# A change to a kernel

A Trainium2 kernel in Tile for eight cores. Each change is traced through the code before it is run; then its result is given, and at the end why.

## The inputs

From the reference program:

~~~python
D_MODEL = 1024
BATCH = 1
SEQ = 512
DEPTH = 1
GLA_HEADS = 4
GLA_DK_HEAD = 64
GLA_DV_HEAD = 128
GLA_DK = GLA_HEADS * GLA_DK_HEAD
GLA_DV = GLA_HEADS * GLA_DV_HEAD
GLA_GATE_RANK = 16
GLA_GATE_TAU = 16.0
GLA_CHUNK = 64
SWA_Q_HEADS = 8
SWA_KV_HEADS = 2
SWA_HEAD_DIM = 64
SWA_WINDOW = 128
SWA_BLOCK = 128
SWA_Q_DIM = SWA_Q_HEADS * SWA_HEAD_DIM
SWA_KV_DIM = SWA_KV_HEADS * SWA_HEAD_DIM
POOL_GROUPS = 4
POOL_GROUP_DIM = 128
POOL_DIM = POOL_GROUPS * POOL_GROUP_DIM
POOL_WINDOWS = (2, 4, 8, 16)
N_BRANCHES = 3
D_FF = 2816
CONV_WIDTH = 3
RMS_EPS = 1e-6
SPLIT_SIZES = (GLA_DK, GLA_DK, GLA_DV, GLA_GATE_RANK, GLA_DV,
               SWA_Q_DIM, SWA_KV_DIM, SWA_KV_DIM,
               POOL_DIM,
               N_BRANCHES * D_MODEL)
N_IN = sum(SPLIT_SIZES)
SPLIT_POINTS = tuple(int(v) for v in np.cumsum(SPLIT_SIZES)[:-1])
kernel_name = "hybrid_gla_swa_pool_gated_convffn"
_drawn_inputs = setup_float32
def setup_float32(seed: int = 0) -> dict:
    key = jax.random.key(0)
    ks = jax.random.split(key, 20)
    L = DEPTH
    def nrm(k, shape, scale):
        return jax.random.normal(k, shape, jnp.float32) * scale
    return {
        "x": nrm(ks[0], (BATCH, SEQ, D_MODEL), 1.0),
        "norm_mix_pre": 1.0 + nrm(ks[1], (L, D_MODEL), 0.05),
        "norm_mix_post": 1.0 + nrm(ks[2], (L, D_MODEL), 0.05),
        "norm_ffn_pre": 1.0 + nrm(ks[3], (L, D_MODEL), 0.05),
        "norm_ffn_post": 1.0 + nrm(ks[4], (L, D_MODEL), 0.05),
        "w_in": nrm(ks[5], (L, D_MODEL, N_IN), D_MODEL ** -0.5),
        "gla_w_gate_up": nrm(ks[6], (L, GLA_GATE_RANK, GLA_DK), GLA_GATE_RANK ** -0.5),
        "gla_b_gate": nrm(ks[7], (L, GLA_DK), 0.1),
        "gla_norm": 1.0 + nrm(ks[8], (L, GLA_DV), 0.05),
        "swa_sinks": nrm(ks[9], (L, SWA_Q_HEADS), 0.5),
        "pool_w": nrm(ks[10], (L, POOL_GROUPS, POOL_GROUP_DIM, POOL_GROUP_DIM), POOL_GROUP_DIM ** -0.5),
        "pool_scale": 1.0 + nrm(ks[11], (L, POOL_DIM), 0.05),
        "w_branch_gla": nrm(ks[12], (L, GLA_DV, D_MODEL), GLA_DV ** -0.5),
        "w_branch_swa": nrm(ks[13], (L, SWA_Q_DIM, D_MODEL), SWA_Q_DIM ** -0.5),
        "w_branch_pool": nrm(ks[14], (L, POOL_DIM, D_MODEL), POOL_DIM ** -0.5),
        "w_out": nrm(ks[15], (L, D_MODEL, D_MODEL), D_MODEL ** -0.5),
        "ffn_w_up": nrm(ks[16], (L, D_MODEL, 2 * D_FF), D_MODEL ** -0.5),
        "ffn_conv_w": nrm(ks[17], (L, CONV_WIDTH, 2 * D_FF), CONV_WIDTH ** -0.5),
        "ffn_conv_b": nrm(ks[18], (L, 2 * D_FF), 0.01),
        "ffn_w_down": nrm(ks[19], (L, D_FF, D_MODEL), D_FF ** -0.5),
    }
def setup_float32(seed=0):
    import zlib
    import numpy as np
    out = dict(_drawn_inputs(seed))
    spreads = {}
    factors = {'gla_b_gate': 2.819, 'swa_sinks': 6.667, 'ffn_conv_b': 6.866}
    for name, (base, spread) in spreads.items():
        noise = np.random.default_rng([zlib.crc32(name.encode()), seed]).standard_normal(out[name].shape)
        drawn = base * np.exp(spread * noise) if base else spread * noise
        out[name] = __import__('jax').numpy.asarray(drawn.astype(out[name].dtype))
    for name, factor in factors.items():
        out[name] = (out[name] * factor).astype(out[name].dtype)
    return out
def setup_inputs():
    return {k: jnp.asarray(v).astype(jnp.bfloat16) for k, v in setup_float32(0).items()}
~~~

## The kernel

This version passes the check below.

~~~python
from contextlib import ExitStack
import numpy as np
import ml_dtypes
import concourse.bass as bass
from concourse import mybir
BF = mybir.dt.bfloat16
F32 = mybir.dt.float32
ACT = mybir.ActivationFunctionType
ALU = mybir.AluOpType
AX = mybir.AxisListType
NPBF = ml_dtypes.bfloat16
G8 = [list(range(8))]
EPS = 1e-6
CLAMP = float(np.exp(40.0))
NEG = -1e30
def input_shard_spec():
    h = ("core_b", "hbm")
    return {
        "gla_w_gate_up": (None, None, h),
        "gla_b_gate": (None, h),
        "gla_norm": (None, h),
        "swa_sinks": (None, h),
        "pool_w": (None, h, None, None),
        "pool_scale": (None, h),
        "ffn_w_down": (None, ("core_a", "core_b", "hbm"), None),
    }
def early_table():
    i = np.arange(128)
    tri = (i[:, None] <= i[None, :]) / 16.0
    bmask = (i[:, None] // 32 == np.arange(4)[None, :]) * 1.0
    return np.concatenate([tri, bmask], 1).astype(NPBF)
def late_table():
    i = np.arange(128)
    comb = (i[:, None] // 4 == i[None, :] // 4) / 1024.0
    sel = np.zeros((128, 196))
    sel[i, 67 + 4 * (i % 16)] = 1.0
    sel2 = np.zeros((128, 2, 132))
    for p in range(64):
        sel2[p, p // 32, 3 + 4 * (p % 32)] = 1.0
    return np.concatenate([comb, sel, sel2.reshape(128, 264)], 1).astype(NPBF)
def core_table():
    tabs = []
    i = np.arange(128)
    for pid in range(8):
        a, g = pid // 4, pid % 4
        w = (2, 4, 8, 16)[g]
        tp, t = i[:, None], i[None, :]
        mats = []
        for blk in range(2):
            tg = t + 128 * (2 * a + blk)
            cnt = np.minimum(tg + 1, w)
            D = ((tp <= t) & (t - tp < w)) / cnt - (tp == t)
            P = ((t + 128 - tp) < w) / cnt * (0.0 if (2 * a + blk) == 0 else 1.0)
            mats += [P, D]
        tabs.append(np.concatenate(mats, 1))
    return np.concatenate(tabs, 0).astype(NPBF)
def flag_table():
    return np.repeat(np.where(np.arange(8) >= 4, 0.0, -1e30), 128).reshape(1024, 1).astype(np.float32)
def kernel(tc, ins, outs):
    nc = tc.nc
    V, S, T, P, SY = nc.vector, nc.scalar, nc.tensor, nc.gpsimd, nc.sync
    x, out = ins["x"][0], outs[0][0]
    wiv = ins["w_in"][0].rearrange("(k p) n -> p k n", p=128)
    id_d = nc.inline_tensor(np.eye(128).astype(NPBF), "id_d")
    cst_d = nc.inline_tensor(early_table(), "cst_d")
    late_d = nc.inline_tensor(late_table(), "late_d")
    core_d = nc.inline_tensor(core_table(), "core_d")
    flag_d = nc.inline_tensor(flag_table(), "flag_d")
    with tc.sbuf_pool(name="sb", bufs=1) as sb, tc.psum_pool(name="pp", bufs=8) as pp, tc.manual_schedule(), ExitStack() as stack:
        def st(name, shape, dt=BF):
            return sb.tile(shape, dt, name=name)
        def ps(shape, dt=F32):
            sz = 512 if dt == F32 else 1024
            t = pp.tile([128, sz], dt, name="bank")
            n = int(np.prod(shape[1:]))
            v = t[:shape[0], 0:n]
            if len(shape) == 3:
                v = v.rearrange("p (a b) -> p a b", a=shape[1])
            elif len(shape) == 4:
                v = v.rearrange("p (a b c) -> p a b c", a=shape[1], b=shape[2])
            return v
        dst = [st(f"dst{i}", [128, 8, 32]) for i in range(3)]
        gts = [st(f"gts{i}", [128, 8, 64]) for i in range(3)]
        hg = [[st(f"hg{i}{j}", [128, 8, 4, 32]) for j in range(2)] if i == 0 else [st("hg1", [128, 8, 8, 32])] for i in range(2)]
        frec = [st(f"frec{i}", [128, 1024]) for i in range(4)]
        yall = [st(f"yall{i}", [128, 8, 256]) for i in range(2)]
        shared = [t[:] for t in (*dst, *gts, *hg[0], *hg[1], *frec, *yall)]
        cc = stack.enter_context(tc.collective(replica_groups=G8, shared_outs=shared, sems=17))
        sems = iter(cc.sems)
        def exchange(o, i, acq, **kw):
            r = next(sems)
            n = cc.remote_dma_broadcast_einops(o, i, remote_sem=r, **kw)
            cc.wait_inc(r, n, acquire=[acq])
            return cc.last_trigger
        ident_t = st("ident_t", [128, 128])
        S.dma_start(out=ident_t[:], in_=id_d[:, :])
        ident = ident_t[:]
        S.preload_act_table_set("natural_log_exp_and_others")
        prm = st("prm", [26, 128])
        xt = [st(f"x{n}", [128, 1024]) for n in range(4)]
        for n in range(4):
            SY.dma_start(out=xt[n][:], in_=x[128 * n:128 * n + 128, :])
            if n == 0:
                SY.dma_start(out=prm[0:8, :], in_=ins["norm_mix_pre"][0].rearrange("(k p) -> k p", p=128))
        warm = st("warm", [128, 512])
        V.memset(warm[:], 0.0)
        epsc = st("epsc", [128, 1], F32)
        V.memset(epsc[:], EPS)
        onec = st("onec", [128, 1], F32)
        V.memset(onec[:], 1.0)
        lnq = st("lnq", [128, 1], F32)
        V.memset(lnq[:], float(np.log(0.125)))
        ln2 = st("ln2", [128, 1], F32)
        V.memset(ln2[:], float(np.log(2.0)))
        lnh = st("lnh", [128, 1], F32)
        V.memset(lnh[:], float(np.log(0.5)))
        on16 = st("on16", [128, 128])
        V.memset(on16[:], 1.0 / 16)
        onesd = st("onesd", [128, 128])
        V.memset(onesd[:], 1.0 / 1024)
        lowb = st("lowb", [128, 4, 32])
        V.memset(lowb[:], 0.0)
        V.memset(lowb[:, :, 16:17], 1.0)
        ek = st("ek", [128, 4, 128], F32)
        V.memset(ek[:], 0.0)
        qTz = st("qTz", [128, 2, 2, 128])
        V.memset(qTz[:], 0.0)
        qz = st("qz", [128, 2, 2, 128])
        V.memset(qz[:], 0.0)
        kh = st("kh", [128, 3, 2, 64])
        V.memset(kh[:, 2, 0, :], 0.0)
        us = st("us", [128, 2, 3, 514])
        V.memset(us[:, :, :, 0:2], 0.0)
        wr = st("wr", [128, 64])
        P.memset(wr[:], 0.0)
        nhalf = st("nhalf", [128, 1], F32)
        P.memset(nhalf[:], -0.5)
        pid = nc.partition_id()
        pa = pid // 4
        ph = pid % 4
        kv = (pid // 2) % 2
        flag = st("flag", [128, 1], F32)
        msk = st("msk", [128, 2, 2, 128])
        sink = st("sink", [128, 2], F32)
        nsink = st("nsink", [128, 2], F32)
        wg = st("wg", [128, 8, 400])
        SY.dma_start(out=wg[:, :, 192:208], in_=wiv[:, :, 1024:1040])
        SY.dma_start(out=wg[:, :, 0:64], in_=wiv[:, :, bass.ds(ph * 64 + 256, 64)])
        SY.dma_start(out=wg[:, :, 64:192], in_=wiv[:, :, bass.ds(ph * 128 + 512, 128)])
        cst = st("cst", [128, 132])
        SY.dma_start(out=cst[:], in_=cst_d[:, :])
        tri, bmask = cst[:, 0:128], cst[:, 128:132]
        SY.dma_start(out=wg[:, :, 208:272], in_=wiv[:, :, bass.ds(ph * 64, 64)])
        SY.dma_start(out=wg[:, :, 272:400], in_=wiv[:, :, bass.ds(ph * 128 + 1040, 128)])
        SY.dma_start(out=flag[:], in_=flag_d[bass.ds(pid * 128, 128), :])
        for b in range(4):
            P.dma_start(out=wr[32 * b:32 * b + 16, :], in_=ins["gla_w_gate_up"][0])
        for b in range(4):
            P.dma_start(out=wr[32 * b + 16:32 * b + 17, :], in_=ins["gla_b_gate"][:, :])
        P.dma_start(out=sink[:], in_=ins["swa_sinks"][0].partition_broadcast(128))
        w2 = st("w2", [128, 8, 384])
        SY.dma_start(out=w2[:, :, 128:192], in_=wiv[:, :, bass.ds(kv * 64 + 2064, 64)])
        SY.dma_start(out=w2[:, :, 192:256], in_=wiv[:, :, bass.ds(kv * 64 + 2192, 64)])
        SY.dma_start(out=w2[:, :, 256:384], in_=wiv[:, :, bass.ds(ph * 128 + 2320, 128)])
        SY.dma_start(out=w2[:, :, 0:128], in_=wiv[:, :, bass.ds(ph * 128 + 1552, 128)])
        wgate = st("wgate", [128, 8, 384])
        for i in range(2):
            SY.dma_start(out=wgate[:, 4 * i:4 * i + 4], in_=wiv[:, 4 * i:4 * i + 4, bass.ds(pid * 384 + 2832, 384)])
        ctab = st("ctab", [128, 512])
        SY.dma_start(out=ctab[:], in_=core_d[bass.ds(pid * 128, 128), :])
        poolw = st("poolw", [128, 128])
        SY.dma_start(out=poolw[:], in_=ins["pool_w"][0, 0])
        xo = st("xo", [64, 1024])
        for a in range(2):
            SY.dma_start(out=xo[32 * a:32 * a + 32, :], in_=x[bass.ds(pid * 32 + 256 * a, 32), :])
        wb = []
        thr = []
        def after(load, first):
            tc.add_manual_dep(load.ins, first.ins.name, mybir.DependencyInfo(mybir.DependencyClass.Sync, mybir.DependencyReason.DATA), reason="queue depth")
        def load(o, i):
            thr.append(SY.dma_start(out=o, in_=i))
            n = 4 if len(thr) <= 12 else 3
            if len(thr) > n:
                after(thr[-1], thr[-1 - n])
        cwr = st("cwr", [8, 352])
        tiny = [dict(out=prm[8 + 8 * i:16 + 8 * i, :], in_=ins[nm][0].rearrange("(k p) -> k p", p=128)) for i, nm in enumerate(("norm_mix_post", "norm_ffn_pre"))]
        tiny += [dict(out=prm[24 + i:25 + i, :], in_=ins[nm][:, :]) for i, nm in enumerate(("gla_norm", "pool_scale"))]
        for i, v in enumerate([ins["ffn_conv_w"][0, j] for j in range(3)] + [ins["ffn_conv_b"][0]]):
            tiny.append(dict(out=cwr[2 * i:2 * i + 2, :], in_=v.rearrange("(h c) -> h c", h=2)[:, bass.ds(pid * 352, 352)]))
        for nm in ("w_branch_pool", "w_branch_gla", "w_branch_swa"):
            t = st(nm, [128, 4, 1024])
            for k in range(4):
                load(t[:, k, :], ins[nm][0, 128 * k:128 * k + 128, :])
                if tiny:
                    SY.dma_start(**tiny.pop(0))
            wb.append(t)
        wbp, wbg, wbs = wb
        wo = st("wo", [128, 8, 1024])
        for k in range(8):
            load(wo[:, k, :], ins["w_out"][0, 128 * k:128 * k + 128, :])
        def heat(n):
            o = ps([128, 512])
            for _ in range(n):
                T.matmul(o, warm[:, 0:128], warm[:], start=True, stop=True)
        heat(6)
        pt = ps([128, 8], BF)
        T.transpose(pt, prm[0:8, :], ident[0:8, 0:8])
        g_pre = st("g_pre", [128, 8], F32)
        V.tensor_copy(g_pre[:], pt)
        hT = st("hT", [128, 8, 512])
        ss0 = st("ss0", [128, 4], F32)
        rs0 = st("rs0", [128, 4], F32)
        junk = st("junk", [128, 1024])
        def xtr(n):
            p = ps([128, 8, 128], BF)
            for k in range(8):
                T.transpose(p[:, k, :], xt[n][:, 128 * k:128 * k + 128], ident)
            return p
        def evac(n, p):
            V.tensor_tensor(out=hT[:, :, 128 * n:128 * n + 128], in0=p, in1=g_pre[:].unsqueeze(2).to_broadcast([128, 8, 128]), op=ALU.mult)
        def rstd(lo, hi):
            S.activation(rs0[:, lo:hi], ss0[:, lo:hi], ACT.Ln, bias=epsc[:], scale=1.0 / 1024)
            S.activation(rs0[:, lo:hi], rs0[:, lo:hi], ACT.Exp, scale=-0.5)
        for n in range(3):
            p = xtr(n)
            if n < 2:
                heat(2)
            evac(n, p)
        pa3, pb3 = ps([128, 4, 128], BF), ps([128, 4, 128], BF)
        for k in range(8):
            T.transpose((pa3, pb3)[k // 4][:, k % 4, :], xt[3][:, 128 * k:128 * k + 128], ident)
        V.tensor_tensor(out=hT[:, 0:4, 384:512], in0=pa3, in1=g_pre[:, 0:4].unsqueeze(2).to_broadcast([128, 4, 128]), op=ALU.mult)
        for n in range(2):
            S.activation(junk[:], xt[n][:], ACT.Square, accum_out=ss0[:, n:n + 1])
        rstd(0, 2)
        for k in range(4):
            S.activation(hT[:, 4 + k, 384:512], pb3[:, k, :], ACT.Copy, scale=g_pre[:, 4 + k:5 + k])
        for n in range(2, 4):
            S.activation(junk[:], xt[n][:], ACT.Square, accum_out=ss0[:, n:n + 1])
        rstd(2, 4)
        hO = st("hO", [128, 8, 256])
        for i in range(2):
            V.tensor_copy(hO[:, :, 128 * i:128 * i + 128], hT[:, :, bass.ds(pa * 256 + 128 * i, 128)])
        bd = st("bd", [128, 4, 64])
        P.tensor_tensor(out=bd[:], in0=wr[:].unsqueeze(1).to_broadcast([128, 4, 64]), in1=bmask.unsqueeze(2).to_broadcast([128, 4, 64]), op=ALU.mult)
        rs0b = st("rs0b", [128, 4])
        P.tensor_copy(rs0b[:], rs0[:])
        P.tensor_scalar(out=nsink[:], in0=sink[:], scalar1=-1.0, scalar2=None, op0=ALU.mult)
        later = st("later", [128, 128])
        P.tensor_scalar(out=later[:], in0=tri, scalar1=16.0, scalar2=None, op0=ALU.mult)
        P.tensor_tensor(out=later[:], in0=later[:], in1=ident, op=ALU.subtract)
        P.tensor_scalar(out=msk[:, 0, 1], in0=later[:], scalar1=NEG, scalar2=None, op0=ALU.mult)
        P.tensor_scalar(out=msk[:, 1, 1], in0=later[:], scalar1=NEG, scalar2=None, op0=ALU.mult)
        P.tensor_scalar(out=msk[:, 1, 0], in0=later[:], scalar1=-NEG, scalar2=NEG, op0=ALU.mult, op1=ALU.add)
        P.tensor_scalar(out=msk[:, 0, 0], in0=msk[:, 1, 0], scalar1=flag[:], scalar2=None, op0=ALU.add)
        tris = st("tris", [128, 128])
        V.tensor_tensor(out=tris[:], in0=on16[:], in1=tri, op=ALU.subtract)
        lhs = [lambda k: hT[:, k, 0:128], lambda k: hT[:, k, 128:256], lambda k: hO[:, k, 0:128], lambda k: hO[:, k, 128:256]]
        def proj(b, w, lo, hi):
            o = ps([128, hi - lo])
            for k in range(8):
                T.matmul(o, lhs[b](k), w[:, k, lo:hi], start=k == 0, stop=k == 7)
            return o
        gz = hO[:].rearrange("p (i a) b -> p i (a b)", a=2)
        gsrc = st("gsrc", [128, 8, 3, 2, 32])
        gpos = [0]
        gps = []
        def fill(n):
            for _ in range(n):
                u = gpos[0]
                if u >= 24:
                    return
                i, k = u // 8, u % 8
                if k == 0:
                    gps.append(ps([128, 512]))
                T.matmul(gps[i], wgate[:, k, 128 * i:128 * i + 128], hT[:, k, :], start=k == 0, stop=k == 7)
                gpos[0] += 1
        rsb = st("rsb", [128, 4], F32)
        kvt = st("kvt", [128, 4, 192])
        qk = st("qk", [128, 2, 2, 64])
        rr = st("rr", [128, 2, 128])
        for h in range(2):
            o = ps([128, 2, 208])
            if h == 1:
                V.tensor_copy(rsb[:, 2:4], rs0[:, bass.ds(pa * 2, 2)])
            r = (rsb if h else rs0)[:, 2 * h:2 * h + 2]
            for b in range(2):
                for k in range(8):
                    T.matmul(o[:, b, :], lhs[2 * h + b](k), wg[:, k, 0:208], start=k == 0, stop=k == 7)
            if h == 1:
                o_own = o
            V.tensor_tensor(out=lowb[:, 2 * h:2 * h + 2, 0:16], in0=o[:, :, 192:208], in1=r.unsqueeze(2).to_broadcast([128, 2, 16]), op=ALU.mult)
            for b in range(2):
                S.activation(kvt[:, 2 * h + b], o[:, b, 0:192], ACT.Copy, scale=r[:, b:b + 1])
        kk, vv = kvt[:, :, 0:64], kvt[:, :, 64:192]
        oq = ps([128, 2, 192])
        def oqp(b, lo, hi):
            for k in range(lo, hi):
                T.matmul(oq[:, b, :], lhs[2 + b](k), wg[:, k, 208:400], start=k == 0, stop=k == 7)
        oqp(0, 0, 3)
        lt = ps([128, 128], BF)
        T.transpose(lt, lowb[:].rearrange("p a b -> p (a b)"), ident)
        lowT = st("lowT", [128, 128])
        V.tensor_copy(lowT[:], lt)
        V.tensor_tensor(out=qk[:, 1], in0=o_own[:, :, 0:64], in1=rsb[:, 2:4].unsqueeze(2).to_broadcast([128, 2, 64]), op=ALU.mult)
        lg = ps([128, 4, 64])
        oqp(0, 3, 8)
        T.matmul(lg, lowT[:], bd[:], start=True, stop=True)
        oqp(1, 0, 8)
        la = st("la", [128, 4, 64], F32)
        S.activation(la[:], lg, ACT.Abs)
        S.activation(la[:], la[:], ACT.Exp, scale=-1.0)
        S.activation(la[:], la[:], ACT.Ln, bias=onec[:])
        V.tensor_tensor(out=qk[:, 0], in0=oq[:, :, 0:64], in1=rsb[:, 2:4].unsqueeze(2).to_broadcast([128, 2, 64]), op=ALU.mult)
        V.tensor_tensor(out=rr[:], in0=oq[:, :, 64:192], in1=rsb[:, 2:4].unsqueeze(2).to_broadcast([128, 2, 128]), op=ALU.mult)
        o1 = ps([128, 2, 128])
        def o1p(i):
            for k in range(8):
                T.matmul(o1[:, i, :], lhs[1](k), w2[:, k, 128 + 128 * i:256 + 128 * i], start=k == 0, stop=k == 7)
        o1p(0)
        gg = st("gg", [128, 4, 64])
        pt = ps([128, 2, 128], BF)
        T.transpose(pt[:, 0, :], qk[:, 1].rearrange("p a b -> p (a b)"), ident)
        T.transpose(pt[:, 1, :], qk[:, 0].rearrange("p a b -> p (a b)"), ident)
        kq = st("kq", [128, 2, 128])
        V.scalar_tensor_tensor(out=gg[:], in0=lg, scalar=0.0, in1=la[:], op0=ALU.min, op1=ALU.subtract)
        kqp = pt
        sr = st("sr", [128, 2, 128], F32)
        w2s = st("w2s", [128, 3, 384])
        kd = st("kd", [128, 3, 2, 64])
        def w2evac(i, o, on_act):
            r = (rs0 if i == 0 else rsb)[:, i + 1:i + 2]
            off = 128 if i == 0 else 0
            if on_act:
                S.activation(w2s[:, i, off:384], o, ACT.Copy, scale=r)
            else:
                V.tensor_scalar(out=w2s[:, i, off:384], in0=o, scalar1=r, scalar2=None, op0=ALU.mult)
        def dup(i):
            V.tensor_copy(kd[:, i], w2s[:, i, 128:192].unsqueeze(1).to_broadcast([128, 2, 64]))
        o1p(1)
        bt = ps([128, 128])
        T.matmul(bt, gg[:, 2:4, :], tri, start=True, stop=True)
        ea = ps([128, 5, 64])
        for s, terms in enumerate((((tris, 0), (on16, 1)), ((tris, 0), (on16, 1), (on16, 2)), ((tris, 1),), ((tris, 1), (on16, 2)), ((tris, 2),))):
            for i, (m, b) in enumerate(terms):
                T.matmul(ea[:, s, :], m[:], gg[:, b, :], start=i == 0, stop=i == len(terms) - 1)
        bT = st("bT", [128, 128], F32)
        V.tensor_copy(bT[:], bt)
        rI = bT[:, 15::32]
        V.tensor_copy(kq[:], kqp)
        dq = st("dq", [128, 4, 32], F32)
        V.tensor_tensor(out=dq[:], in0=bT[:].rearrange("p (a b) -> p a b", a=4), in1=rI.unsqueeze(2).to_broadcast([128, 4, 32]), op=ALU.subtract)
        kt_ = st("kt_", [128, 4, 128])
        for i in range(4):
            S.activation(ek[:, i, 0:32 * i + 32], bT[:, 0:32 * i + 32], ACT.Exp, bias=bT[:, 15 + 32 * i:16 + 32 * i], scale=-1.0)
            if i == 0:
                S.activation(dq[:], dq[:], ACT.Exp, bias=ln2[:])
            V.scalar_tensor_tensor(out=kt_[:, i, :], in0=ek[:, i, :], scalar=CLAMP, in1=kq[:, 0, :], op0=ALU.min, op1=ALU.mult)
            if i == 1:
                for b in range(2):
                    r = slice(64 * b, 64 * b + 64)
                    V.scalar_tensor_tensor(out=qz[r, 0, b, :], in0=dq[r].rearrange("p a b -> p (a b)"), scalar=2 * CLAMP, in1=kq[r, 1, :], op0=ALU.min, op1=ALU.mult)
        ex = st("ex", [128, 5, 64], F32)
        S.activation(ex[:, 0:4, :], ea[:, 0:4, :], ACT.Exp, bias=flag[:])
        S.activation(ex[:, 4, :], ea[:, 4, :], ACT.Exp)
        V.tensor_tensor(out=kh[:, 0:2], in0=ex[:, 0:4, :].rearrange("p (b t) d -> p b t d", b=2),
                        in1=kk[:, 0:2, :].unsqueeze(2).to_broadcast([128, 2, 2, 64]), op=ALU.mult)
        V.tensor_tensor(out=kh[:, 2, 1, :], in0=ex[:, 4, :], in1=kk[:, 2, :], op=ALU.mult)
        eb = st("eb", [128, 128], F32)
        S.activation(eb[:], bT[:], ACT.Exp, bias=lnq[:])
        for b in range(2):
            r = slice(64 * b, 64 * b + 64)
            P.tensor_tensor(out=qz[r, 1, b, :], in0=eb[r], in1=kq[r, 1, :], op=ALU.mult)
        w2evac(0, o1.rearrange("p a b -> p (a b)"), True)
        o2 = proj(2, w2, 0, 384)
        w2evac(1, o2, True)
        at = ps([128, 2, 128])
        fill(1)
        for i in range(4):
            T.matmul(at[:, :, 32 * i:32 * i + 32], kt_[:, i, :], qz[:, 0, :, 32 * i:32 * i + 32], start=True, stop=True)
        atb = st("atb", [128, 2, 128])
        V.tensor_tensor(out=atb[:], in0=at, in1=tri.unsqueeze(1).to_broadcast([128, 2, 128]), op=ALU.mult)
        s2 = ps([128, 128])
        fill(1)
        for i in range(3):
            T.matmul(s2, kh[:, i].rearrange("p a b -> p (a b)"), vv[:, i, :], start=i == 0, stop=i == 2)
        S2 = st("S2", [128, 128])
        V.tensor_copy(S2[:], s2)
        o3 = ps([128, 384])
        def o3p(lo, hi):
            for k in range(lo, hi):
                T.matmul(o3, lhs[3](k), w2[:, k, 0:384], start=k == 0, stop=k == 7)
        o3p(0, 4)
        og = ps([128, 2, 128])
        for b in range(2):
            T.matmul(og[:, b, :], atb[:, b, :], vv[:, 2 + b, :], start=True, stop=False)
            T.matmul(og[:, b, :], qz[:, 1, b, :], S2[:], start=False, stop=True)
        dup(0)
        dup(1)
        ssg = st("ssg", [128, 2], F32)
        for b in range(2):
            S.activation(junk[:, 0:128], og[:, b, :], ACT.Square, accum_out=ssg[:, b:b + 1])
        S.activation(ssg[:], ssg[:], ACT.Ln, bias=epsc[:], scale=1.0 / 128)
        S.activation(ssg[:], ssg[:], ACT.Exp, scale=-0.5, bias=lnh[:])
        S.preload_act_table_set("exp_and_others")
        S.activation(sr[:], rr[:], ACT.Tanh, scale=0.5)
        o3p(4, 8)
        kT = st("kT", [128, 3, 128])
        pt = ps([128, 3, 128], BF)
        for i in range(2):
            T.transpose(pt[:, i, :], kd[:, i].rearrange("p a b -> p (a b)"), ident)
        T.transpose(pt[:, 2, :], w2s[:, 1, 0:128], ident)
        V.tensor_copy(kT[:, 0:2], pt[:, 0:2, :])
        V.tensor_copy(qTz[0:64, 0, 0, :], pt[0:64, 2, :])
        V.tensor_copy(qTz[64:128, 0, 1, :], pt[64:128, 2, :])
        w2evac(2, o3, False)
        dup(2)
        P.tensor_scalar(out=sr[:], in0=sr[:], scalar1=1.0, scalar2=None, op0=ALU.add)
        P.tensor_tensor(out=sr[:], in0=sr[:], in1=rr[:], op=ALU.mult)
        sc = [None, None]
        kTf = kT[:].rearrange("p a b -> p (a b)")
        dp = ps([128, 2, 128])
        dps = st("dps", [128, 2, 128])
        def scores(b):
            sc[b] = ps([128, 2, 256])
            for hh in range(2):
                T.matmul(sc[b][:, hh, :], qTz[:, b, hh, :], kTf[:, 128 * b:128 * b + 256], start=True, stop=True)
        def pooled(b):
            for i in range(2):
                T.matmul(dp[:, b, :], w2s[:, b + i, 256:384], ctab[:, 256 * b + 128 * i:128 + 256 * b + 128 * i], start=i == 0, stop=i == 1)
        mx = st("mx", [128, 2, 2], F32)
        sm = [ek[:].rearrange("p (h a) b -> p h (a b)", h=2), st("sm", [128, 2, 256], F32)[:]]
        nm = st("nm", [128, 2, 2], F32)
        es = st("es", [128, 2, 2], F32)
        pb = st("pb", [128, 2, 2, 256])
        den = st("den", [128, 2, 2], F32)
        def softmax(b):
            for hh in range(2):
                V.tensor_tensor_reduce(out=sm[b][:, hh], in0=sc[b][:, hh, :], in1=msk[:, b].rearrange("p a k -> p (a k)"), scale=1.0, scalar=NEG,
                                       op0=ALU.add, op1=ALU.max, accum_out=mx[:, b, hh:hh + 1])
            V.scalar_tensor_tensor(out=nm[:, b, :], in0=mx[:, b, :], scalar=-0.125, in1=nsink[:], op0=ALU.mult, op1=ALU.min)
            for hh in range(2):
                S.activation(pb[:, b, hh, :], sm[b][:, hh], ACT.Exp, bias=nm[:, b, hh:hh + 1], scale=0.125, accum_out=den[:, b, hh:hh + 1])
        fill(3)
        scores(0)
        softmax(0)
        fill(4)
        pt = ps([128, 2, 128], BF)
        T.transpose(pt[:, 0, :], kd[:, 2].rearrange("p a b -> p (a b)"), ident)
        T.transpose(pt[:, 1, :], w2s[:, 2, 0:128], ident)
        V.tensor_copy(kT[:, 2], pt[:, 0, :])
        V.tensor_copy(qTz[0:64, 1, 0, :], pt[0:64, 1, :])
        V.tensor_copy(qTz[64:128, 1, 1, :], pt[64:128, 1, :])
        pc = ps([128, 26], BF)
        T.transpose(pc, prm[:], ident[0:26, 0:26])
        pcol = st("pcol", [128, 26], F32)
        g_post, g_ffn, gcol = pcol[:, 8:16], pcol[:, 16:24], pcol[:, 24:26]
        V.tensor_copy(pcol[:], pc)
        pooled(0)
        pooled(1)
        scores(1)
        V.tensor_copy(dps[:], dp)
        softmax(1)
        fill(3)
        yp = ps([128, 256])
        T.matmul(yp, poolw[:], dps[:], start=True, stop=True)
        rbp = ps([128, 512])
        for n in range(4):
            T.matmul(rbp[:, 128 * n:128 * n + 128], rs0b[:, n:n + 1].to_broadcast([128, 128]), ident, start=True, stop=True)
        rb = st("rb", [128, 512], F32)
        V.tensor_tensor(out=es[:], in0=nm[:], in1=sink[:].unsqueeze(1).to_broadcast([128, 2, 2]), op=ALU.add)
        S.activation(es[:], es[:], ACT.Exp)
        S.copy(rb[:], rbp)
        def gate(i):
            V.tensor_tensor(out=gz[:, i, :], in0=gps[i], in1=rb[:], op=ALU.mult)
            S.activation(gsrc[:, :, i, :, :].rearrange("p s a j -> p a s j"), gz[:, i].rearrange("p (a s j) -> p a s j", a=2, s=8), ACT.Tanh, scale=0.5)
        ogb = st("ogb", [128, 2, 128])
        for b in range(2):
            V.scalar_tensor_tensor(out=ogb[:, b, :], in0=og[:, b, :], scalar=ssg[:, b:b + 1], in1=sr[:, b, :], op0=ALU.mult, op1=ALU.mult)
        pTs = st("pTs", [128, 8, 128])
        for b in range(2):
            pT = ps([128, 4, 128], BF)
            for hh in range(2):
                for kb in range(2):
                    T.transpose(pT[:, 2 * hh + kb, :], pb[:, b, hh, 128 * kb:128 * kb + 128], ident)
            if b == 0:
                fill(4)
                V.tensor_copy(pTs[:, 0:4], pT)
            else:
                S.copy(pTs[:, 4:8], pT)
                gate(0)
        pt = ps([128, 2, 128], BF)
        for b in range(2):
            T.transpose(pt[:, b, :], ogb[:, b, :], ident)
        src = [st(f"src{i}", [128, 256]) for i in range(3)]
        def a2a(i):
            exchange(dst[i][:], src[i][:].rearrange("p (s j) -> p s j", s=8), dst[i][:], rearrange="R p s j -> s p R j")
        V.tensor_scalar(out=src[0][:].rearrange("p (b t) -> p b t", b=2), in0=pt, scalar1=gcol[:, 0:1], scalar2=None, op0=ALU.mult)
        a2a(0)
        S.activation(src[2][:], yp, ACT.Copy, scale=gcol[:, 1:2])
        a2a(2)
        V.tensor_tensor(out=den[:], in0=den[:], in1=es[:], op=ALU.add)
        V.reciprocal(den[:], den[:])
        os_ = ps([128, 4, 64])
        fill(2)
        for b in range(2):
            for hh in range(2):
                for kb in range(2):
                    T.matmul(os_[:, 2 * b + hh, :], pTs[:, 4 * b + 2 * hh + kb, :], w2s[:, b + kb, 192:256], start=kb == 0, stop=kb == 1)
        ob = st("ob", [128, 4, 64])
        V.tensor_tensor(out=ob[:], in0=os_, in1=den[:].rearrange("p a b -> p (a b)").unsqueeze(2).to_broadcast([128, 4, 64]), op=ALU.mult)
        def send_gate(i):
            return exchange(gts[i][:], gsrc[:, :, i].rearrange("p s n j -> p s (n j)"), gts[i][:], rearrange="R p s u -> s p R u")
        fill(2)
        pt = ps([128, 2, 128], BF)
        for b in range(2):
            T.transpose(pt[:, b, :], ob[:, 2 * b:2 * b + 2].rearrange("p a b -> p (a b)"), ident)
        fill(24)
        V.tensor_copy(src[1][:].rearrange("p (b t) -> p b t", b=2), pt)
        a2a(1)
        send_gate(0)
        gate(1)
        send_gate(1)
        gate(2)
        e2 = send_gate(2)
        wu = st("wu", [128, 8, 2, 352])
        wuv = ins["ffn_w_up"][0].rearrange("(k p) n -> p k n", p=128)
        for i in range(2):
            for hf in range(2):
                ld = SY.dma_start(out=wu[:, 4 * i:4 * i + 4, hf, :], in_=wuv[:, 4 * i:4 * i + 4, bass.ds(pid * 352 + 2816 * hf, 352)])
                if i + hf == 0:
                    after(ld, e2)
        late = st("late", [128, 588])
        SY.dma_start(out=late[:], in_=late_d[:, :])
        sel = late[:, 128:324]
        sel2 = late[0:64, 324:588].rearrange("p (a m) -> p a m", a=2)
        mb = st("mb", [128, 8, 64])
        bq = st("bq", [128, 3, 8, 64])
        mq = st("mq", [128, 32, 64])
        for b, w in ((0, wbg), (2, wbp), (1, wbs)):
            for dh in range(2):
                o = ps([128, 4, 64])
                for d in range(4):
                    for h in range(4):
                        T.matmul(o[:, d, :], w[:, h, 512 * dh + 128 * d:512 * dh + 128 * d + 128], dst[b][:, h::4, :], start=h == 0, stop=h == 3)
                S.mul(bq[:, b, 4 * dh:4 * dh + 4], o, 0.5)
        mt = mq[:, 0:8]
        bqf = bq[:].rearrange("p b d t -> p (b d) t")
        def prod(i, b):
            c0 = 8 * b + (i - 8 * b) % 3
            V.tensor_tensor(out=mq[:, 8 + c0:16 + 8 * b:3], in0=bqf[:, c0:8 * b + 8:3], in1=gts[i][:, (c0 - i) // 3:(8 * b + 7 - i) // 3 + 1], op=ALU.mult)
        prod(0, 0)
        V.tensor_tensor(out=mt, in0=bq[:, 0], in1=bq[:, 2], op=ALU.add)
        prod(0, 2)
        prod(1, 0)
        prod(1, 2)
        V.tensor_tensor(out=mt, in0=mt, in1=bq[:, 1], op=ALU.add)
        S.preload_act_table_set("natural_log_exp_and_others")
        pt = ps([128, 8, 64], BF)
        for k in range(8):
            T.transpose(pt[:, k, :], xo[:, 128 * k:128 * k + 128], ident[0:64, 0:64])
        xT = st("xT", [128, 8, 64])
        S.copy(xT[:], pt)
        cps = ps([128, 3, 8], BF)
        for m in range(3):
            sz = 128 if m < 2 else 96
            T.transpose(cps[0:sz, m, :], cwr[:, 128 * m:128 * m + sz], ident[0:8, 0:8])
        cw = st("cw", [128, 3, 4, 2], F32)
        S.copy(cw[:, 0:2].rearrange("p m i h -> p m (i h)"), cps[:, 0:2])
        S.copy(cw[0:96, 2].rearrange("p i h -> p (i h)"), cps[0:96, 2])
        mq4 = mq[:].rearrange("p (b h d) t -> p h b (d t)", b=4, h=2)
        mr = st("mr", [128, 2, 256])
        for i in range(3):
            prod(i, 1)
        prod(2, 0)
        prod(2, 2)
        for h in range(2):
            V.tensor_tensor(out=mr[:], in0=mq4[:, h, 0:2], in1=mq4[:, h, 2:4], op=ALU.add)
            V.tensor_tensor(out=mb[:, 4 * h:4 * h + 4].rearrange("p d t -> p (d t)"), in0=mr[:, 0], in1=mr[:, 1], op=ALU.add)
        heat(6)
        ow = [ps([128, 4, 64]) for _ in range(2)]
        for h in range(2):
            T.matmul(ow[h], warm[:, 0:128], warm[:, 0:256], start=True, stop=False)
        for h in range(2):
            for d in range(8):
                for k in range(4 * h, 4 * h + 4):
                    T.matmul(ow[d // 4][:, d % 4, :], wo[:, k, 128 * d:128 * d + 128], mb[:, k, :], start=False, stop=k == 7 and d % 4 == 3)
        def bc(c):
            return c.unsqueeze(2).to_broadcast([128, 8, 64])
        def msum(src_):
            r = ps([128, 64])
            for k in range(8):
                T.matmul(r, onesd, src_[:, k, :], start=k == 0, stop=k == 7)
            return r
        def rstd2(r, m):
            t = st(f"{r}l", [128, 64], F32)
            S.activation(t[:], m, ACT.Ln, bias=epsc[:])
            o = st(r, [128, 64])
            S.activation(o[:], t[:], ACT.Exp, scale=-0.5)
            return o
        sq = st("sq", [128, 8, 64])
        mgn = st("mgn", [128, 8, 64])
        x2b = st("x2b", [128, 8, 64])
        x2g = st("x2g", [128, 8, 64])
        hs = [slice(0, 4), slice(4, 8)]
        for h in range(2):
            S.activation(sq[:, hs[h]], ow[h], ACT.Square)
            V.tensor_tensor(out=mgn[:, hs[h]], in0=ow[h], in1=bc(g_post)[:, hs[h]], op=ALU.mult)
        rs = rstd2("rs", msum(sq))
        V.tensor_tensor(out=mgn[:], in0=mgn[:], in1=rs[:].unsqueeze(1).to_broadcast([128, 8, 64]), op=ALU.mult)
        for h in range(2):
            V.tensor_tensor(out=x2b[:, hs[h]], in0=mgn[:, hs[h]], in1=xT[:, hs[h]], op=ALU.add)
            if h == 0:
                S.activation(sq[:, 0:4], x2b[:, 0:4], ACT.Square)
            else:
                V.tensor_tensor(out=sq[:, 4:8], in0=x2b[:, 4:8], in1=x2b[:, 4:8], op=ALU.mult)
        heat(3)
        rs2 = rstd2("rs2", msum(sq))
        V.tensor_tensor(out=x2g[:], in0=x2b[:], in1=bc(g_ffn), op=ALU.mult)
        hsrc = [st(f"hsrc{a}", [128, 8, 32]) for a in range(2)]
        for a in range(2):
            ts = slice(32 * a, 32 * a + 32)
            V.tensor_tensor(out=hsrc[a][:], in0=x2g[:, :, ts], in1=rs2[:, ts].unsqueeze(1).to_broadcast([128, 8, 32]), op=ALU.mult)
            for j, g in enumerate(hg[a]):
                n = 8 // len(hg[a])
                e3 = exchange(g[:].rearrange("p r k t -> p r (k t)"), hsrc[a][:, n * j:n * j + n].rearrange("p k t -> p (k t)"), g[:], repeat="R p f -> S p R f")
        wd = st("wd", [128, 3, 1024])
        wdd = ins["ffn_w_down"][0]
        for m in range(3):
            sz = 128 if m < 2 else 96
            ld = SY.dma_start(out=wd[0:sz, m, :], in_=wdd[128 * m:128 * m + sz, :])
            if m == 0:
                after(ld, e3)
        g_fin = st("g_fin", [128, 256])
        SY.dma_start(out=g_fin[:], in_=ins["norm_ffn_post"][0].rearrange("(q c) -> q c", q=4).unsqueeze(0).to_broadcast([32, 4, 256]))
        x2o = st("x2o", [128, 2, 256])
        def residual():
            p = [ps([64, 4, 128], BF) for _ in range(2)]
            for k in range(8):
                T.transpose(p[k // 4][:, k % 4, :], x2b[:, k, :], ident)
            heat(4)
            x2t = xt[3][0:64, :]
            S.copy(x2t[:, 0:512], p[0].rearrange("p a b -> p (a b)"))
            V.tensor_copy(x2t[:, 512:1024], p[1].rearrange("p a b -> p (a b)"))
            S.preload_act_table_set("gelu_apprx_tanh_and_others")
            q = [ps([128, 256]) for _ in range(2)]
            for cq in range(4):
                for a in range(2):
                    T.matmul(q[a], sel2[:, a, 3 - cq:131 - cq], x2t[:, 256 * cq:256 * cq + 256], start=cq == 0, stop=cq == 3)
            for a in range(2):
                S.copy(x2o[:, a], q[a])
        gT = [st(f"gT{a}", [128, 3, 256]) for a in range(2)]
        cv = [[st(f"cv{i}_{j}", [128, 256]) for i in range(5)] for j in range(2)]
        fsrc = xt
        def conv(a, m, previous):
            sz = 128 if m < 2 else 96
            def mm(o, hf, k):
                T.matmul(o, wu[:, k, hf, 128 * m:128 * m + sz], (hg[a][k // 4][:, :, k % 4, :] if a == 0 else hg[a][0][:, :, k, :]), start=k == 0, stop=k == 7)
            if a + m == 0:
                o = [ps([128, 256]) for _ in range(2)]
                for kh in range(2):
                    for hf in range(2):
                        for k in range(4 * kh, 4 * kh + 4):
                            mm(o[hf], hf, k)
            else:
                ob2 = ps([128, 2, 256])
                o = [ob2[:, hf, :] for hf in range(2)]
                for hf in range(2):
                    for k in range(8):
                        mm(o[hf][0:sz], hf, k)
            base = 2 + 256 * a
            c = cv[(3 * a + m) % 2]
            last = (a, m) == (1, 2)
            if last:
                gelu(*previous)
            if a + m == 0:
                for hf in range(2):
                    S.copy(us[0:sz, hf, m, base:base + 256], o[hf][0:sz])
            else:
                S.copy(us[0:sz, :, m, base:base + 256], ob2[0:sz])
            if previous and not last:
                gelu(*previous)
            for hf in range(2):
                S.activation(c[2 * hf][0:sz], o[hf][0:sz], ACT.Identity, scale=cw[0:sz, m, 2, hf:hf + 1], bias=cw[0:sz, m, 3, hf:hf + 1])
            for hf in range(2):
                c0, c1 = c[2 * hf], c[2 * hf + 1]
                V.scalar_tensor_tensor(out=c1[0:sz], in0=us[0:sz, hf, m, base - 1:base + 255], scalar=cw[0:sz, m, 1, hf:hf + 1],
                                       in1=c0[0:sz], op0=ALU.mult, op1=ALU.add)
                V.scalar_tensor_tensor(out=c0[0:sz], in0=us[0:sz, hf, m, base - 2:base + 254], scalar=cw[0:sz, m, 0, hf:hf + 1],
                                       in1=c1[0:sz], op0=ALU.mult, op1=ALU.add)
        def gelu(a, m):
            sz = 128 if m < 2 else 96
            c = cv[(3 * a + m) % 2]
            S.activation(c[4][0:sz], c[0][0:sz], ACT.Gelu_apprx_tanh)
            V.tensor_tensor(out=gT[a][0:sz, m, :].rearrange("p (h s j) -> p s h j", h=2, s=8), in0=c[4][0:sz].rearrange("p (s h j) -> p s h j", s=8, h=2),
                            in1=c[2][0:sz].rearrange("p (s h j) -> p s h j", s=8, h=2), op=ALU.mult)
        dacc = {}
        def down(a, nn, lo, hi, cols=(0, 1)):
            for c in cols:
                if lo == 0:
                    dacc[a, nn, c] = ps([128, 512])
                for m in range(lo, hi):
                    sz = 128 if m < 2 else 96
                    T.matmul(dacc[a, nn, c], gT[a][0:sz, m, 128 * nn:128 * nn + 128], wd[0:sz, m, 512 * c:512 * c + 512], start=m == 0, stop=m == 2)
        def out_copy(a, nn, c, on_act):
            (S.copy if on_act else V.tensor_copy)(fsrc[2 * a + nn][:, 512 * c:512 * c + 512], dacc[a, nn, c])
        def send(a, nn):
            f = fsrc[2 * a + nn]
            t = frec[2 * a + nn]
            exchange(t[:], f[:], t[:], rearrange="R (S j) c -> S (R j) c")
        fps, fgs, sfs, rfs = {}, {}, {}, {}
        def fsum(a, nn):
            fps[a, nn] = ps([128, 256])
            for cq in range(4):
                q = nn * 64 + cq
                T.matmul(fps[a, nn], sel[:, 67 - q:195 - q], frec[2 * a + nn][:, 256 * cq:256 * cq + 256], start=cq == 0, stop=cq == 3)
        def fin_square(a, nn):
            r, f = slice(64 * nn, 64 * nn + 64), fps[a, nn]
            if nn == 0:
                fgs[a], sfs[a], rfs[a] = st(f"fg{a}", [128, 256], F32), st(f"sf{a}", [128, 1], F32), st(f"rf{a}", [128, 1], F32)
            S.activation(junk[r, 0:256], f[r], ACT.Square, accum_out=sfs[a][r])
            V.tensor_tensor(out=fgs[a][r], in0=f[r], in1=g_fin[r], op=ALU.mult)
        def fin_rstd(a, nn):
            r, rf = slice(64 * nn, 64 * nn + 64), rfs[a]
            mf = ps([128, 1])
            T.matmul(mf, comb[r, :], sfs[a][r], start=True, stop=True)
            if a == 0:
                V.tensor_scalar(out=rf[r], in0=mf[r], scalar1=EPS, scalar2=None, op0=ALU.add)
                P.tensor_tensor(out=rf[r], in0=rf[r], in1=nhalf[r], op=ALU.pow)
            else:
                S.activation(rf[r], mf[r], ACT.Ln, bias=epsc[r])
                S.activation(rf[r], rf[r], ACT.Exp, scale=-0.5)
        ysrc = [st(f"ysrc{a}", [128, 256]) for a in range(2)]
        def fin_out(a, nn):
            r = slice(64 * nn, 64 * nn + 64)
            V.scalar_tensor_tensor(out=ysrc[a][r], in0=fgs[a][r], scalar=rfs[a][r], in1=x2o[r, a, :], op0=ALU.mult, op1=ALU.add)
            t = yall[a][r]
            exchange(t, ysrc[a][r, :], t, repeat="R p f -> S p R f")
            ov = out[256 * a:256 * a + 256, :].rearrange("(r h j) (q c) -> h (j q) r c", r=8, h=2, q=4)
            (S if a + nn == 2 else SY).dma_start(out=ov[nn], in_=t)
        comb = st("comb", [128, 128], F32)
        V.tensor_copy(comb[:], late[:, 0:128])
        residual()
        tiles = [(a, m) for a in range(2) for m in range(3)]
        for i in range(5):
            conv(*tiles[i], tiles[i - 1] if i else None)
        down(0, 0, 0, 3)
        out_copy(0, 0, 0, True)
        out_copy(0, 0, 1, True)
        send(0, 0)
        down(0, 1, 0, 3, (0,))
        conv(*tiles[5], tiles[4])
        down(0, 1, 0, 3, (1,))
        out_copy(0, 1, 0, True)
        down(1, 0, 0, 2)
        down(1, 1, 0, 2)
        gelu(*tiles[5])
        out_copy(0, 1, 1, True)
        send(0, 1)
        fsum(0, 0)
        fin_square(0, 0)
        down(1, 0, 2, 3)
        down(1, 1, 2, 3)
        for nn in range(2):
            for c in range(2):
                out_copy(1, nn, c, c == 0)
            send(1, nn)
        fin_rstd(0, 0)
        fsum(0, 1)
        fin_square(0, 1)
        S.preload_act_table_set("natural_log_exp_and_others")
        fin_out(0, 0)
        heat(3)
        fin_rstd(0, 1)
        fin_out(0, 1)
        heat(2)
        fsum(1, 0)
        fsum(1, 1)
        fin_square(1, 0)
        fin_square(1, 1)
        fin_rstd(1, 0)
        fin_rstd(1, 1)
        fin_out(1, 0)
        fin_out(1, 1)
~~~

## The check

Each version is built for the chip and then run in the instruction-level simulator with its race detector on. The run must end, and the outputs must be finite and agree with the reference within bounds. A version can fail by a data race, a semaphore race, a deadlock, NaN or inf, wrong values, a read of memory that it has not written, or a refusal by the build. The simulator fills memory that was never written with NaN and refuses most reads of bytes that still belong to an earlier tile. Tile gives a tile its slot at its first write; tiles of one tag take their slots in the order in which the code first writes them, while other ready work may be reordered; a deadlock over slots is found when the kernel is built.

## Change 1, to the kernel above

~~~diff
--- before.py
+++ after.py
@@ -3,6 +3,7 @@
 import ml_dtypes
 import concourse.bass as bass
 from concourse import mybir
+from concourse.libnrt import CoreAddress, get_dma_mask_from_physical, logical_to_physical_core_id
 BF = mybir.dt.bfloat16
 F32 = mybir.dt.float32
 ACT = mybir.ActivationFunctionType
@@ -92,6 +93,17 @@
             n = cc.remote_dma_broadcast_einops(o, i, remote_sem=r, **kw)
             cc.wait_inc(r, n, acquire=[acq])
             return cc.last_trigger
+        def gather(o, i):
+            r = next(sems)
+            for arm in tc.SwitchCoreId([mybir.EngineType.Pool], n=128):
+                rank = arm.logical % 8
+                def phys(k):
+                    return logical_to_physical_core_id(arm.logical - rank + k, arm.node_id_4)
+                root = CoreAddress.from_physical(phys(0))
+                mask = get_dma_mask_from_physical(phys(rank), phys(0))
+                cc.remote_dma(o[:, rank, :], i, remote_sem=r, pid=root.pnc, routing_id=root.rid, dma_engine_mask=mask)
+                if rank == 0:
+                    cc.wait_inc(r, sum(get_dma_mask_from_physical(phys(k), phys(0)).bit_count() for k in range(8)), acquire=[o])
         ident_t = st("ident_t", [128, 128])
         S.dma_start(out=ident_t[:], in_=id_d[:, :])
         ident = ident_t[:]
@@ -735,7 +747,7 @@
             r = slice(64 * nn, 64 * nn + 64)
             V.scalar_tensor_tensor(out=ysrc[a][r], in0=fgs[a][r], scalar=rfs[a][r], in1=x2o[r, a, :], op0=ALU.mult, op1=ALU.add)
             t = yall[a][r]
-            exchange(t, ysrc[a][r, :], t, repeat="R p f -> S p R f")
+            gather(t, ysrc[a][r, :])
             ov = out[256 * a:256 * a + 256, :].rearrange("(r h j) (q c) -> h (j q) r c", r=8, h=2, q=4)
             (S if a + nn == 2 else SY).dma_start(out=ov[nn], in_=t)
         comb = st("comb", [128, 128], F32)
~~~

### Trace

1. The hunks in order.
- Hunk 1 imports `CoreAddress`, `get_dma_mask_from_physical` and `logical_to_physical_core_id`.
- Hunk 2 adds `gather(o, i)`. It takes one semaphore from `sems`, opens a switch over 128 core ids on Pool, issues one `cc.remote_dma` per arm, and issues one `cc.wait_inc` in the arms where `rank == 0`.
- Hunk 3 replaces the `exchange` in `fin_out` with `gather(t, ysrc[a][r, :])`. It touches `yall[0]`, `yall[1]`, the two `ysrc` tiles and four semaphores. The output DMA after it is unchanged.

2. Semaphore budget: does the new helper take more than `sems=17` provides?
- `a2a` takes 3 and `send_gate` takes 3.
- The `hg` loop takes 2 for a=0 and 1 for a=1, so 3. `send` takes 4.
- That makes 13. `fin_out` runs four times, so 17.
- `r = next(sems)` stands outside the arm loop, so each `gather` takes one name and not 128. The total stays 17 and `next` does not run out.

3. Shapes: does the remote write fit?
- `t = yall[a][r]` is [64, 8, 256], with r = 0:64 or 64:128.
- `o[:, rank, :]` is [64, 256] and `ysrc[a][r, :]` is [64, 256], both BF.
- Rank 0 names columns 0:256 of the partition row, rank 3 names 768:1024, and rank 7 names 1792:2048. The eight writes are disjoint.
- Both operands are SBUF. No PSUM is named, so the rule that neither Pool nor DMA reaches PSUM is not touched.
- No tile is added, so the space total does not change.

4. Ranks: which core does each arm address?
- For logical id 0, `rank` = 0 and `phys(0)` is logical core 0.
- For id 3, `rank` = 3 and `arm.logical - rank + 0` is again 0. For id 7 it is 0.
- For id 11, `rank` = 3 and the root is 8, the first core of another group of eight.
- With the eight cores numbered 0 to 7, every sender names core 0 through `pid=root.pnc, routing_id=root.rid`. No arm names cores 1 to 7 as a destination.

5. Semaphore count: can the root's wait pass early or never?
- The wait is for `sum(get_dma_mask_from_physical(phys(k), phys(0)).bit_count() for k in range(8))`. Each sender k uses the mask from the same two arguments.
- If each engine in a mask posts one increment, the total equals the sum exactly. An early pass would need the sum to be reached without one sender, which equal counts exclude.
- The body of `remote_dma` is not printed, so its increment per engine is not established here.
- The name `r` is fresh for each call. The semaphore is written only on core 0, where the only wait stands, so cores 1 to 7 hold no wait that would lack its increments.

6. Order on the sending side: is `ysrc` ready when the DMA reads it?
- `V.scalar_tensor_tensor(out=ysrc[a][r], ...)` writes it, and the remote call names the same slice as its input.
- The language automates the semaphore from the Vector write to the Pool switch.
- `fin_out(0, 1)` writes partitions 64:128 of the same tile while the earlier send may still read 0:64. Those bytes are disjoint.

7. Order on core 0: can the output DMA read before all eight blocks arrive?
- The rank 0 arm contains `cc.wait_inc(r, ..., acquire=[o])`, and `o` is the `t` that the DMA reads.
- The acquire attaches the arrival to that tile, so the output DMA on SY or S has a producer to follow.
- A full set of arrivals gives [64, 8, 256] complete on core 0. The layout matches the replaced `repeat="R p f -> S p R f"`, whose destination is indexed p, R, f in the same way.
- On core 0 the values would therefore be the earlier ones.

8. The other cores: who writes `yall[a][r]` on core 3 before its output DMA reads it?
- All writers of the name `yall` in the printed code: the tiles are created by `st(f"yall{i}", [128, 8, 256])`, listed in `shared`, and written only in `fin_out`. No memset covers them.
- Before the change, the broadcast delivered every rank's block to every core.
- After it, core 3 runs its arm: `cc.remote_dma(o[:, 3, :], ...)` goes to the root's memory, not to core 3's own. Even block 3 is not put into core 3's `yall`.
- The arm's `if rank == 0` is false, so no wait and no acquire run there.
- Control then reaches `(S if a + nn == 2 else SY).dma_start(out=ov[nn], in_=t)`, which stands outside the switch with no condition on the core.

9. Following that read.
- First call, a=0, nn=0: core 3 reads partitions 0:64 × 2048 elements. None was written on that core, and the fill there is NaN.
- Second call, a=0, nn=1: partitions 64:128, the same.
- Calls three and four read `yall[1]`, the same.
- `ov` covers `out[256 * a:256 * a + 256, :]`, and the four calls cover all 512 rows. The whole output of cores 1 to 7 is thus NaN copied from memory never written.
- This does not depend on timing. No remote write to `yall` on those cores exists at all.

10. Could another part of the code supply these bytes or make the output on those cores irrelevant?
- `out = outs[0][0]` is taken on every core, and the printed code has an `input_shard_spec` but no output specification limiting the result to core 0.
- Whether the comparison reads only core 0's copy is not in the printed lines. If it does, step 7 gives correct values and the NaN stays unseen.
- As printed, the check asks for finite outputs.

11. Neighbours on Pool.
- The switch adds branches between the earlier `P.tensor_tensor` with `ALU.pow` and the kernel's end. No Pool compute follows the last `gather`.
- The root's wait may hold Pool on core 0 before its next `gather`. The other cores send without waiting for core 0's Pool, and core 0's first send precedes its own wait. The arrivals needed for call 1 do not need core 0's call 2, so no cycle appears.
- The Trainium skill does not say how a core switch around a remote DMA is built, so a refusal by the builder stays possible but unsupported.

12. Weighing.
- The certain fault is on cores 1 to 7, where the unconditional output DMA copies a `yall` that nobody filled there. With NaN in unwritten memory, it should surface as non-finite output. A report naming the unwritten read itself is the near alternative.
- A pass would require that only core 0's copy counts. The riskiest access would then be core 0's read of `t`, closed by `wait_inc(..., acquire=[o])`.
- The forecast is NaN in the outputs of the cores other than the root.

Verdict before the run: it produces NaN or inf (chance of passing: 38 in 100).

### Result

The version read memory that it had not written, or went out of bounds.

~~~text
concourse.bass_interp.WorkerFailure: Worker process crashed during simulation: 2 (exit code 1), 4 (exit code 1), 6 (exit code 1), 7 (exit code 1), 8 (exit code 1)
Worker 2 raised RuntimeError: Attempt to read data for sbuf tensor yall0_115 (id: 19) accessed memory that's uninitialized
(The other workers' errors are in this exception's `raised`, and on stderr.)
~~~

## Trying a fix

Steps 8 and 9 found this fault. The message's `yall0_115` is `yall[0]`, which the first two `fin_out` calls read on every core. The output DMA must run only where blocks arrive, so it belongs in the `rank == 0` arm, after its `wait_inc`.

~~~diff
--- before.py
+++ after.py
@@ -94,5 +94,5 @@
             cc.wait_inc(r, n, acquire=[acq])
             return cc.last_trigger
-        def gather(o, i):
+        def gather(o, i, y):
             r = next(sems)
             for arm in tc.SwitchCoreId([mybir.EngineType.Pool], n=128):
@@ -105,4 +105,5 @@
                 if rank == 0:
                     cc.wait_inc(r, sum(get_dma_mask_from_physical(phys(k), phys(0)).bit_count() for k in range(8)), acquire=[o])
+                    P.dma_start(out=y, in_=o)
         ident_t = st("ident_t", [128, 128])
         S.dma_start(out=ident_t[:], in_=id_d[:, :])
@@ -748,7 +749,6 @@
             V.scalar_tensor_tensor(out=ysrc[a][r], in0=fgs[a][r], scalar=rfs[a][r], in1=x2o[r, a, :], op0=ALU.mult, op1=ALU.add)
             t = yall[a][r]
-            gather(t, ysrc[a][r, :])
             ov = out[256 * a:256 * a + 256, :].rearrange("(r h j) (q c) -> h (j q) r c", r=8, h=2, q=4)
-            (S if a + nn == 2 else SY).dma_start(out=ov[nn], in_=t)
+            gather(t, ysrc[a][r, :], ov[nn])
         comb = st("comb", [128, 128], F32)
         V.tensor_copy(comb[:], late[:, 0:128])
~~~

Cores other than the root no longer read `yall`, and on the root the DMA waits for that arm's count. The DMA moves to Pool, the only engine of the switch. Its wait can hold the root's next send, but no sender needs that send for the current call, so no cycle forms. The main risk is that the outputs of the other cores, now unwritten, are compared too; the semaphore total per `gather` is a smaller one. Chance of passing: 45 in 100.

The patched version passed the check.

The pass confirms that the check does not need `out` written on cores 1 to 7, which the patched version leaves unwritten there; it was not run on a chip. The patch cures the fault and keeps the gather. It gives up those cores' output copies and, on the root, the overlap of each output wait with Pool's next send, since the DMA leaves SY and S for Pool.

## Why change 1 failed

The output DMA stood after the switch's join, where a dependent waits for the largest count over the arms, and the join pads the other arms up to it. That released the DMA on the non-root cores with no data behind it. The deciding rule, that a read of uninitialized memory is refused, is in the message. Before the change, `repeat="R p f -> S p R f"` pushed every block to every core.

On a chip, by the code, those cores would copy leftover SBUF bytes into their own `out`, and core 0 would still get all eight blocks. Only the checker objects, provided core 0's copy alone is used; not run on a chip.

The trace in hindsight. The cause was reached in step 8, but the predicted form was wrong: step 9's "NaN copied from memory never written" and step 12's "NaN in the outputs" were a refused read, which step 12 named only as "the near alternative".

Step 5, "written only on core 0, where the only wait stands", is false: on every core a dependent after the join waits for the largest count, and the join pads the other arms. Its conclusion that no wait on cores 1 to 7 lacks its increments holds, because the padding supplies them.

Step 11, "The root's wait may hold Pool", is false: `cc.wait_inc` by default executes nothing and holds no engine. In the patched version it is the output DMA on Pool that waits.

Step 10's doubt is settled: the patched version passes although the non-root cores never write `out`, so the comparison does not need their copies. But step 10's conclusion for that case, "the NaN stays unseen", is false: the simulator refuses the read itself, whichever copies are compared. Step 5's increments per engine rested on an unprinted body. Step 11's doubt about a refusal by the builder is settled, as the version ran.

To carry over. When an all-to-all broadcast becomes a gather to one root, list every read after it that still runs on all cores, and check who writes those bytes on each non-root core; a padded wait delivers no data.
